# A change to a kernel

A Trainium2 kernel in raw Bass for eight cores. Each change is traced through the code before it is run; then its result is given, and at the end why.

## The inputs

From the reference program:

~~~python
D_MODEL = 2048
BATCH = 1
SEQ = 512
DEPTH = 1
DEC_BATCH = 8
DEC_SEQ = 16
PAST_LEN = 1024
CHUNK = 64
HEAD_DIM = 128
H_FOX = 8
H_BAND = 8
W_FOX = H_FOX * HEAD_DIM
W_BAND = H_BAND * HEAD_DIM
LEFT_CHUNKS = 8
BAND_CHUNKS = LEFT_CHUNKS + 1
BAND_WINDOW = LEFT_CHUNKS * CHUNK
REL_MAX = 128
Q_BLOCK = 128
N_KEYS = 128
N_EXPERTS = N_KEYS * N_KEYS
PEER_HEADS = 8
PEER_TOPK = 16
PEER_QDIM = 256
PEER_HALF = PEER_QDIM // 2
PEER_BLOCK = 128
EPS = 1e-6
FORGET_BIAS = 3.0
ADA_SCALE = 0.5
C_IN = 3 * W_FOX + H_FOX + 3 * W_BAND + 2 * D_MODEL
kernel_name = 'fox_band_peer_adaln_streaming_step'
_drawn_inputs = setup_inputs
def setup_inputs(seed: int = 0) -> dict:
    key = jax.random.key(seed)
    ks = jax.random.split(key, 24)
    nrm = lambda k, shape, s: jax.random.normal(k, shape, jnp.float32) * s
    band_len = min(BAND_WINDOW, PAST_LEN)
    return {
        'x_prompt': nrm(ks[0], (BATCH, SEQ, D_MODEL), 1.0),
        'x_sample': nrm(ks[1], (DEC_BATCH, DEC_SEQ, D_MODEL), 1.0),
        'c_prompt': nrm(ks[2], (BATCH, D_MODEL), 1.0),
        'c_sample': nrm(ks[3], (DEC_BATCH, D_MODEL), 1.0),
        'cache_fox_k': nrm(ks[4], (DEPTH, DEC_BATCH, PAST_LEN, H_FOX, HEAD_DIM), 1.0),
        'cache_fox_v': nrm(ks[5], (DEPTH, DEC_BATCH, PAST_LEN, H_FOX, HEAD_DIM), 1.0),
        'cache_fox_logf': jax.nn.log_sigmoid(FORGET_BIAS + nrm(ks[6], (DEPTH, DEC_BATCH, PAST_LEN, H_FOX), 1.0)),
        'cache_band_k': nrm(ks[7], (DEPTH, DEC_BATCH, band_len, H_BAND, HEAD_DIM), 1.0),
        'cache_band_v': nrm(ks[8], (DEPTH, DEC_BATCH, band_len, H_BAND, HEAD_DIM), 1.0),
        'w_ada': nrm(ks[9], (DEPTH, D_MODEL, 6 * D_MODEL), ADA_SCALE * D_MODEL ** -0.5),
        'b_ada': nrm(ks[10], (DEPTH, 6 * D_MODEL), 0.01),
        'norm_mix': 1.0 + nrm(ks[11], (DEPTH, D_MODEL), 0.01),
        'norm_ffn': 1.0 + nrm(ks[12], (DEPTH, D_MODEL), 0.01),
        'w_in': nrm(ks[13], (DEPTH, D_MODEL, C_IN), D_MODEL ** -0.5),
        'b_forget': FORGET_BIAS + nrm(ks[14], (DEPTH, H_FOX), 0.5),
        'rel_bias': nrm(ks[15], (DEPTH, H_BAND, 2 * REL_MAX + 1), 0.5),
        'w_branch_fox': nrm(ks[16], (DEPTH, W_FOX, D_MODEL), W_FOX ** -0.5),
        'w_branch_band': nrm(ks[17], (DEPTH, W_BAND, D_MODEL), W_BAND ** -0.5),
        'w_out': nrm(ks[18], (DEPTH, D_MODEL, D_MODEL), D_MODEL ** -0.5),
        'w_query': nrm(ks[19], (DEPTH, D_MODEL, PEER_HEADS * PEER_QDIM), D_MODEL ** -0.5),
        'sub_keys': nrm(ks[20], (DEPTH, PEER_HEADS, 2, N_KEYS, PEER_HALF), PEER_HALF ** -0.5),
        'expert_u': nrm(ks[21], (DEPTH, N_EXPERTS, D_MODEL), D_MODEL ** -0.5),
        'expert_v': nrm(ks[22], (DEPTH, N_EXPERTS, D_MODEL), 1.0),
        'norm_final': 1.0 + nrm(ks[23], (D_MODEL,), 0.01),
    }
def setup_inputs(seed=0):
    import zlib
    import numpy as np
    out = dict(_drawn_inputs(seed))
    spreads = {}
    factors = {'cache_fox_logf': 13.344,
     'cache_band_k': 2.686,
     'norm_mix': 5.972,
     'norm_ffn': 11.108,
     'rel_bias': 2.801,
     'norm_final': 33.128}
    for name, (base, spread) in spreads.items():
        noise = np.random.default_rng([zlib.crc32(name.encode()), seed]).standard_normal(out[name].shape)
        drawn = base * np.exp(spread * noise) if base else spread * noise
        out[name] = __import__('jax').numpy.asarray(drawn.astype(out[name].dtype))
    for name, factor in factors.items():
        out[name] = (out[name] * factor).astype(out[name].dtype)
    return out
~~~

## The kernel

This version passes the check below. Parts that the changes do not touch are left out, as marked.

~~~python
from contextlib import ExitStack
import numpy as np
import concourse.bass as bass
from concourse import mybir
F32 = mybir.dt.float32
F32R = mybir.dt.float32r
U32 = mybir.dt.uint32
ALU = mybir.AluOpType
ACT = mybir.ActivationFunctionType
AX = mybir.AxisListType
P = 128
CORES = 8
D = 2048
DC = D // P
# ... lines 15 to 20 left out
H, HD = 8, 128
PAIRS = H // 2
# ... lines 23 to 26 left out
WIDE = 512
NBLK = D // WIDE
# ... lines 29 to 32 left out
NKEY, TOPK = 128, 16
NEXP = NKEY * NKEY
ADA_BLOCKS = 6 * NBLK
ADA_FIRST = 2 * NBLK
ADA_EARLY = ADA_FIRST + 1
ADA_LATE = ADA_BLOCKS - 2
TILE = 1024
KPT = TILE // WIDE
RAW, SPLIT = 8, 3
# ... lines 42 to 44 left out
class Chip:
    def __init__(self, nc, ctx):
        self.nc, self.ctx = nc, ctx
        self.psum = ctx.enter_context(nc.psum_tensor("psum", [P, 8 * WIDE], F32))
# ... lines 49 to 56 left out
    def sem(self, name):
        return self.nc.alloc_semaphore(name=name)
    def bank(self, b, n=1):
        return self.psum[:, b * WIDE:(b + n) * WIDE]
# ... lines 61 to 76 left out
class WeightStream:
    def __init__(self, c, plan):
        self.c, self.plan = c, plan
        self.raw = c.sb("weight_raw", [P, RAW, TILE])
        self.hi = [c.sb(f"weight_hi{s}", [P, TILE], F32R) for s in range(SPLIT)]
        self.lo = [c.sb(f"weight_lo{s}", [P, TILE], F32R) for s in range(SPLIT)]
        self.loaded = [c.sem(f"weight_loaded{s}") for s in range(RAW)]
# ... lines 84 to 98 left out
    def past_splits(self, at, extra):
        left = sum(kind != "whole" for kind, _ in self.plan[:at]) + extra
        for n, (kind, _) in enumerate(self.plan):
            left -= kind != "whole"
            if left < 0:
                return min(n, at + RAW)
        return min(len(self.plan), at + RAW)
    def load(self, sp, until):
        while self.issued < min(until, len(self.plan)):
            n = self.issued
            if n >= RAW:
                before = n - RAW
                kind = self.plan[before][0]
                if kind == "whole":
                    sp.wait_ge(self.whole_used, self.count[before] + 1)
                else:
                    sp.wait_ge(self.divided[kind], self.cut[before] + 1)
            sp.dma_start(self.raw[:, n % RAW], self.plan[n][1]).then_inc(self.loaded[n % RAW], 16)
            self.issued += 1
    def round(self, act, until):
        while self.cut_hi < min(until, len(self.plan)):
# ... lines 120 to 124 left out
            act.wait_ge(self.loaded[n % RAW], 16 * (n // RAW + 1))
            if j >= SPLIT:
                act.wait_ge(self.split_used, j - SPLIT + 1)
            act.activation(self.hi[j % SPLIT][:], self.raw[:, n % RAW], ACT.Copy).then_inc(self.rounded, 1)
    def subtract(self, eng, who, until):
        while self.cut_lo[who] < min(until, len(self.plan)):
# ... lines 131 to 136 left out
            eng.tensor_tensor(self.lo[j % SPLIT][:], self.raw[:, n % RAW], self.hi[j % SPLIT][:].bitcast(F32),
# ... lines 138 to 144 left out
    def next_whole(self, pe):
        n = self.at
        self.at += 1
        pe.wait_ge(self.loaded[n % RAW], 16 * (n // RAW + 1))
        return self.raw[:, n % RAW]
def load_consts(c, inp, names):
    return {n: c.sb(f"const_{n}", list(inp[n].shape)) for n in names}
class Ada:
    def __init__(self, c, ws, k):
        self.c, self.ws, self.k = c, ws, k
        self.cond_act = k["cond"]
        self.rows = [c.sb(f"ada_rows{b}", [P, WIDE]) for b in range(2)]
        self.features = c.sb("ada_features", [P, ADA_FIRST * 4, 2])
        self.staged = c.sb("ada_staged", [OWN, WIDE])
        self.dram = c.nc.dram_tensor("ada_tokens", [ADA_BLOCKS - ADA_FIRST, OWN, WIDE], F32, kind="Internal").ap()
        self.rows_ready, self.cond_ready = c.sem("ada_rows_ready"), c.sem("cond_ready")
        self.stored = c.sem("ada_stored")
    def multiply_tile(self, pe, n, i):
# ... lines 163 to 166 left out
        for kk in range(KPT):
            chunk = i * KPT + kk
            q = chunk % 4
            mm = pe.matmul(bank[q * QUAD:(q + 1) * QUAD, :], self.cond_act[:, chunk, :], w[:, kk * WIDE:(kk + 1) * WIDE],
                           start=(chunk < 4), stop=(chunk >= DC - 4), skip_group_check=True)
        mm.then_inc(self.ws.whole_used, 1)
    def multiply(self, pe, n):
        for i in range(WIDE_TILES):
# ... lines 175 to 194 left out
    def keep(self, dve, n):
# ... lines 196 to 201 left out
        else:
            m = n - ADA_FIRST
            if n >= ADA_LATE:
                dve.tensor_copy(self.late[:, m * WIDE:(m + 1) * WIDE], a[0:OWN, :]).then_inc(c.out_read, 1)
# ... lines 206 to 210 left out
    def store(self, act, n, read):
        m = n - ADA_FIRST
        act.wait_ge(self.c.out_read, read)
        act.dma_start(self.dram[m], self.staged[:]).then_inc(self.stored, 16)
def first_stage(c, inp, ws, ada, k, xm_hi, xm_lo):
    nc = c.nc
    with ExitStack() as tmp:
# ... lines 218 to 222 left out
        small_in = c.sem("small_in")
# ... lines 224 to 227 left out
        first_tiles = ADA_EARLY * WIDE_TILES
        with nc.Block() as block:
            @block.sync
            def _(sp):
                ws.load(sp, RAW)
                for q in range(4):
                    sp.dma_start(x[:, 4 * q:4 * q + 4, :],
                                 inp["x_features"][4 * q:4 * q + 4].rearrange("k p t -> p k t")).then_inc(x_in[q], 16)
                ws.load(sp, first_tiles + RAW)
            @block.scalar
            def _(act):
                for name, buf in k.items():
                    act.dma_start(buf[:], inp[name]).then_inc(small_in, 16)
                act.wait_ge(small_in, 16 * len(k))
# ... lines 242 to 270 left out
            def _(pe):
                pe.wait_ge(small_in, 16 * len(k))
                pe.wait_ge(ada.cond_ready, 1)
                for n in range(ADA_FIRST):
# ... lines 275 to 277 left out
                    if n == NBLK - 1:
# ... lines 279 to 293 left out
            def _(dve):
                dve.wait_ge(small_in, 16 * len(k))
                for n in range(ADA_FIRST):
# ... lines 297 to 299 left out
                    if n == NBLK - 1:
# ... lines 301 to 334 left out
def wide_tile(ws, pe, out, x_hi, x_lo, i, tiles):
    w_hi, w_lo = ws.next_split(pe)
    for kk in range(KPT):
        chunk, at = i * KPT + kk, slice(kk * WIDE, (kk + 1) * WIDE)
        pe.matmul(out, x_hi(chunk), w_hi[:, at], start=(chunk == 0), stop=False, skip_group_check=True)
        pe.matmul(out, x_hi(chunk), w_lo[:, at], start=False, stop=False, skip_group_check=True)
        mm = pe.matmul(out, x_lo(chunk), w_hi[:, at], start=False, stop=(chunk == tiles * KPT - 1), skip_group_check=True)
    mm.then_inc(ws.split_used, 1)
def whole_product(ws, pe, out, x, tiles):
    for i in range(tiles):
        w = ws.next_whole(pe)
        for kk in range(KPT):
            chunk = i * KPT + kk
            mm = pe.matmul(out, x(chunk), w[:, kk * WIDE:(kk + 1) * WIDE], start=(chunk == 0),
                           stop=(chunk == tiles * KPT - 1), skip_group_check=True)
# ... lines 350 to 363 left out
WIDE_TILES = DC // KPT
def second_schedule():
    steps = [("forget",), ("query", 0), ("forget_turn",), ("query", 1), ("forget_sum",), ("query", 2), ("query", 3)]
    ada = [(n, i) for n in range(ADA_EARLY, ADA_LATE) for i in range(WIDE_TILES)]
    gate = [(g, i) for g in range(2 * NBLK) for i in range(WIDE_TILES)]
    turns, stores = [], []
    def some_ada(count):
# ... lines 371 to 376 left out
        for n, i in ada[:count]:
            steps.append(("ada", n, i))
            if i == WIDE_TILES - 1:
                turns.append(n)
        del ada[:count]
    def some_gate(count):
        for g, i in gate[:count]:
            steps.append(("gate", g, i))
            if i == WIDE_TILES - 1:
# ... lines 386 to 408 left out
    last = 2 * PAIRS - 1
    for step in (("scores", last), ("turn_v", last), ("turn", last), ("s_scores", 1), ("values", last), ("s_vrows", 1),
# ... lines 411 to 416 left out
def tiles_of_step(step):
    return {"forget": 2, "query": WIDE_TILES, "kv": 2, "ada": 1, "gate": 1}.get(
        step[0], (8, 4)[step[1]] if step[0] in ("s_scores", "s_values") else 0)
def second_stage(c, inp, ws, ada, k, xm_hi, xm_lo, y_t, gate_rows, proj, logf_out):
# ... lines 421 to 423 left out
    with ExitStack() as tmp:
        sb = lambda name, shape, dt=F32: c.sb(name, shape, dt, tmp)
        q_rows = sb("q_rows", [OWN, 2, WIDE])
# ... lines 427 to 436 left out
        staged = sb("gate_staged", [OWN, WIDE])
# ... lines 438 to 462 left out
        with nc.Block() as block:
            @block.sync
            def _(sp):
                ws.load(sp, ws.mix_from + RAW)
            @block.gpsimd
            def _(pool):
                pool.memset(q_pad[:], 0.0).then_inc(zeroed, 1)
                ws.subtract(pool, "pool", ws.mix_from)
            @block.tensor
            def _(pe):
                kv_slot, probs = {}, {}
                own = lambda buf: lambda i: buf[:, i, 0:OWN]
                for step in steps:
# ... lines 476 to 493 left out
                    elif name == "query":
                        a, _ = c.take_slot(pe)
                        wide_product(ws, pe, a[0:OWN, :], own(xm_hi), own(xm_lo), WIDE_TILES)
# ... lines 497 to 504 left out
                    elif name == "gate":
# ... lines 506 to 508 left out
                        wide_tile(ws, pe, c.bank(7)[0:OWN, :], own(xm_hi), own(xm_lo), i, WIDE_TILES)
                        if i == WIDE_TILES - 1:
# ... lines 511 to 566 left out
                    elif name == "s_scores":
# ... lines 568 to 570 left out
                        pe.wait_ge(ada.rows_ready, ADA_EARLY + sum(s[0] == "ada" for s in steps[:steps.index(step)]) // WIDE_TILES)
# ... lines 572 to 647 left out
            def _(act):
                act.dma_start(past_rows[:, 0:PAST], inp["cache_logf"]).then_inc(past_in, 16)
                act.dma_start(kv[:, 1, :, 0:TP], inp["cum_mask"]).then_inc(cum_in, 16)
                for b in range(2):
                    act.dma_start(bias[:, b, :], inp["band_bias"][b]).then_inc(bias_in[b], 16)
                at = ws.ada_from
                for step in steps:
# ... lines 655 to 669 left out
                    elif name == "scores":
# ... lines 671 to 673 left out
                        if step[1] == PAIRS - 1:
                            act.wait_ge(exped, i + 1)
                            act.dma_start(k["mask"][:], inp["band_mask"]).then_inc(mask_in, 16)
                        elif PAIRS <= step[1] < 2 * PAIRS - 2:
                            b = step[1] % 2
                            act.dma_start(bias[:, b, :], inp["band_bias"][step[1] - PAIRS + 2]).then_inc(bias_in[b], 16)
                        elif step[1] == 2 * PAIRS - 1:
                            act.dma_start(s_bias[:, 0:L[1]], inp["sample_bias"]).then_inc(s_bias_in, 16)
                    elif name == "gate_store":
                        act.wait_ge(gate_read, step[1] + 1)
                        act.dma_start(gate_rows[step[1]], staged[:]).then_inc(gate_stored, 16)
# ... lines 685 to 693 left out
                act.wait_ge(gate_stored, 16 * 2 * NBLK)
# ... lines 695 to 697 left out
            def _(dve):
# ... lines 699 to 710 left out
                for step in steps:
# ... lines 712 to 747 left out
                    elif name == "gate" and step[2] == WIDE_TILES - 1:
# ... lines 749 to 753 left out
                    elif name == "kv":
                        p, m = step[1], step[2]
                        a, b = c.full_slot(dve)
                        if m == 0 and p >= 2:
                            dve.wait_ge(kv_stored[p % 2], 16 * (p // 2))
                        r, h = head(p, m % 2)
                        dve.tensor_copy(new[:, r, m // 2, h, :], a[:, 0:TS])
                        dve.tensor_copy(kv[:, p % 2, m, 0:HALF], a[:, 0:HALF])
                        read(dve.tensor_copy(kv[:, p % 2, m, HALF:T], b[:, 0:HALF]))
                    elif name == "ada" and step[2] == WIDE_TILES - 1:
                        ada.copy(dve, step[1])
                    elif name == "ada_turn":
                        ada.keep(dve, step[1])
                    elif name == "scores":
                        softmax(place[step], c.bank(6), prob[:])
                    elif name == "turn_v":
                        slot = c.full_slot(dve)
                        for a in range(2):
                            op = dve.tensor_copy(v_tok[:, a].rearrange("p t d -> p (t d)"), slot[a])
                        read(op)
                    elif name == "turn":
                        a, _ = c.full_slot(dve)
                        read(dve.tensor_copy(prob_t[:].rearrange("p t q -> p (t q)"), a))
                    elif name == "values":
                        r, h0 = head(step[1], 0)
                        a, _ = c.full_slot(dve)
                        read(dve.tensor_copy(y_t[:, r, h0:h0 + 2, TS:OWN], a[:, 0:2 * CH].rearrange("p (a t) -> p a t", t=CH)))
                    elif name == "s_scores":
                        r = step[1]
                        dve.wait_ge(zeroed, 1)
                        dve.wait_ge(c.out_read, c.emptied)
                        dve.tensor_copy(q_pad[:, :, 0:TS], q_t[:, r * H:(r + 1) * H, 0:TS]).then_inc(pad_ready, 1)
                        softmax(place[step], c.bank(4, 3)[:, 0:L[r]], s_prob[:, 0:L[r]])
                    elif name == "s_vrows":
                        a, b = c.full_slot(dve)
                        dve.tensor_copy(v_rows[:, 0:512], a[0:TS, :])
                        read(dve.tensor_copy(v_rows[:, 512:1024], b[0:TS, :]))
                    elif name == "s_turn":
                        nk = past[step[1]] // P
                        a, b = c.full_slot(dve)
                        op = dve.tensor_copy(s_prob_t[:, 0:4, :].rearrange("p k q -> p (k q)"), a)
                        if nk == 8:
                            op = dve.tensor_copy(s_prob_t[:, 4:8, :].rearrange("p k q -> p (k q)"), b)
                        read(op)
                        a, _ = c.full_slot(dve)
                        read(dve.tensor_copy(s_prob_t[0:TS, nk, :], a[0:TS, 0:P]))
                    elif name == "s_values":
                        a, _ = c.full_slot(dve)
                        read(dve.tensor_copy(o_rows[:], a[:, 0:2 * HD]))
                    elif name == "s_back":
                        a, _ = c.full_slot(dve)
                        pairs_of = y_t[:, step[1], :, 0:TS].rearrange("p (g r) i -> p g r i", r=2)
                        for odd in range(2):
                            turned = a[:, odd * P:(odd + 1) * P].rearrange("p (g r i) -> p g r i", r=2, i=TS)
                            op = dve.tensor_copy(pairs_of[:, :, odd], turned[:, :, odd])
                        read(op)
def third_stage(c, inp, ws, ada, k, y_t, gate_rows, x_own, idx_t, gate_t, x_norm, ada_rows):
    nc = c.nc
    with ExitStack() as tmp:
        sb = lambda name, shape, dt=F32: c.sb(name, shape, dt, tmp)
        mixed = sb("mixed", [P, DC, OWN])
        merged = sb("merged", [OWN, D])
        square = sb("square", [OWN, D])
        part = square[:, 0:2 * WIDE].rearrange("t (b n) -> t b n", n=WIDE)
        gain = sb("gain_rows", [OWN, D])
        col = sb("norm_cols", [OWN, 3 + NBLK])
        q_rows = merged[:, 0:2 * WIDE].rearrange("t (b n) -> t b n", n=WIDE)
        q_t = sb("peer_q_t", [P, 2, 4, OWN])
        keys = sb("sub_keys", [P, 2 * H, NKEY])
        top = sb("top_keys", [OWN, H, 2, TOPK])
        top_at = sb("top_keys_at", [OWN, H, 2, TOPK], U32)
        top_atf = sb("top_keys_atf", [OWN, H, 2, TOPK])
        cand = square[:].rearrange("t (h a b) -> t h a b", h=H, a=TOPK)
        best = sb("best", [OWN, H, TOPK])
        best_at = sb("best_at", [OWN, H, TOPK], U32)
        rank_at = sb("rank_at", [OWN, 2, H, TOPK], U32)
        rank = sb("rank", [OWN, 2, H, TOPK])
        found = sb("found", [OWN, 3, H * TOPK])
        chosen = found[:].rearrange("t s (h a) -> t s h a", a=TOPK)
        most = sb("best_of_all", [OWN, H, 1])
# ... lines 834 to 840 stand in the diff
        def query_slot(eng, n, which):
            u = first_query + 3 * n + which
            eng.wait_ge(*c.full_at[u])
            return c.slot(u)[0]
        ada.late = ada_rows
# ... lines 846 to 860 stand in the diff
                for g in range(2 * NBLK):
                    a, _ = c.take_slot(pe)
                    r = g // NBLK
                    whole_product(ws, pe, a[0:OWN, :], lambda i: y_t[:, r, i, :], H // KPT)
                def turn_own(src, blocks_ready=None):
                    for half in range(2):
                        slot = c.take_slot(pe)
                        if blocks_ready:
                            pe.wait_ge(blocks_ready, (half + 1) * NBLK // 2)
                        for i in range(8):
                            mm = pe.transpose(slot[i // 4][:, (i % 4) * OWN:(i % 4 + 1) * OWN],
                                              src[:, (half * 8 + i) * P:(half * 8 + i + 1) * P], k["ident"][0:OWN, 0:OWN])
                        mm.then_inc(c.out_ready, 1)
                        c.count_fill()
                pe.wait_ge(c.out_read, c.filled)
                turn_own(merged)
                pe.wait_ge(c.out_read, c.filled)
                for n in range(NBLK):
                    a, _ = c.take_slot(pe)
# ... lines 880 to 886 stand in the diff
                    filled = c.filled
                    a, _ = c.take_slot(pe)
                    pe.wait_ge(c.out_read, filled)
                    for i in range(4):
                        mm = pe.transpose(a[:, i * OWN:(i + 1) * OWN], q_rows[:, n % 2, i * P:(i + 1) * P], k["ident"][0:OWN, 0:OWN])
                    mm.then_inc(c.out_ready, 1)
                    c.count_fill()
                    filled = c.filled
                    a, _ = c.take_slot(pe)
                    pe.wait_ge(c.out_read, filled)
                    for i in range(4):
                        mm = pe.matmul(a[0:OWN, i * P:(i + 1) * P], q_t[:, n % 2, i, :], keys[:, 4 * n + i, :], start=True, stop=True)
                    mm.then_inc(c.out_ready, 1)
                    c.count_fill()
                for n in range(ADA_LATE, ADA_BLOCKS):
                    ada.multiply(pe, n)
                pe.wait_ge(sem["found"], 1)
                a, _ = c.take_slot(pe)
                pe.transpose(a[:, 0:OWN], found[:, 0, :], k["ident"][0:OWN, 0:OWN]).then_inc(c.out_ready, 1)
                c.count_fill()
                pe.wait_ge(sem["found"], 2)
                a, _ = c.take_slot(pe)
                pe.transpose(a[:, 0:OWN], found[:, 2, :], k["ident"][0:OWN, 0:OWN]).then_inc(c.out_ready, 1)
                c.count_fill()
                for n in range(ADA_LATE, ADA_BLOCKS):
# ... lines 912 to 919 stand in the diff
                    act.activation(sig[:, 1, n * WIDE:(n + 1) * WIDE], x_own[:, n * WIDE:(n + 1) * WIDE], ACT.Square,
                                   accum_out=col[:, 3 + n:4 + n]).then_inc(sem["squares"], 1)
                act.wait_ge(sem["xn"], 1)
                act.activation(col[:, 1:2], col[:, 1:2], ACT.Sqrt).then_inc(sem["root"], 1)
                def exp_best(n):
                    act.wait_ge(sem["shifted"], n + 1)
                    act.activation(best[:, 2 * n:2 * n + 2], best[:, 2 * n:2 * n + 2], ACT.Exp).then_inc(sem["exp"], 1)
                for n in range(NBLK):
                    a = query_slot(act, n, 0)
                    act.activation(q_rows[:, n % 2, :], a[0:OWN, :], ACT.Copy).then_inc(c.out_read, 1)
                    a = query_slot(act, n, 1)
                    act.activation(q_t[:, n % 2], a[:, 0:4 * OWN].rearrange("p (i t) -> p i t", t=OWN),
                                   ACT.Copy).then_inc(c.out_read, 1)
                    a = query_slot(act, n, 2)
                    act.activation(score[:, 4 * n:4 * n + 4, :], a[0:OWN, :].rearrange("t (m k) -> t m k", k=NKEY),
                                   ACT.Copy).then_inc(c.out_read, 1)
                    if n:
                        exp_best(n - 1)
                exp_best(NBLK - 1)
            @block.vector
            def _(dve):
                def read(op):
                    op.then_inc(c.out_read, 1)
                def keep_turned():
                    for half in range(2):
                        slot = c.full_slot(dve)
                        for j in range(2):
                            at = slice(half * 8 + j * 4, half * 8 + j * 4 + 4)
                            op = dve.tensor_copy(mixed[:, at, :], slot[j][:, 0:4 * OWN].rearrange("p (i t) -> p i t", t=OWN))
                        read(op)
                for g in range(2 * NBLK):
                    r, at = g // NBLK, slice(g % NBLK * WIDE, (g % NBLK + 1) * WIDE)
                    a, _ = c.full_slot(dve)
                    dve.wait_ge(sem["gated"], r + 1)
                    if r == 0:
                        read(dve.tensor_tensor(merged[:, at], a[0:OWN, :], sig[:, r, at], ALU.mult))
                    else:
                        dve.tensor_tensor(part[:, g % 2], a[0:OWN, :], sig[:, r, at], ALU.mult).then_inc(sem["scaled"], 1)
# ... lines 958 to 965 stand in the diff
                    read(dve.tensor_tensor(part[:, n % 2], a[0:OWN, :], ada_rows[:, at], ALU.mult))
                    dve.wait_ge(c.out_read, c.emptied)
                    dve.tensor_tensor(x_own[:, at], x_own[:, at], part[:, n % 2], ALU.add).then_inc(sem["x2"], 1)
                scale_at = slice(2 * D, 3 * D)
                dve.scalar_tensor_tensor(out=gain[:], in0=ada_rows[:, scale_at], scalar=1.0, in1=gain[:],
                                         op0=ALU.add, op1=ALU.mult).then_inc(sem["scaled"], 1)
                dve.wait_ge(sem["squares"], NBLK)
                dve.tensor_reduce(col[:, 0:1], col[:, 3:3 + NBLK], AX.X, ALU.add).then_inc(sem["scaled"], 1)
                dve.wait_ge(sem["scaled"], NBLK + 2)
                dve.tensor_scalar(col[:, 1:2], col[:, 0:1], 1.0 / D, EPS, ALU.mult, ALU.add).then_inc(sem["xn"], 1)
                dve.wait_ge(sem["root"], 1)
                dve.reciprocal(col[:, 2:3], col[:, 1:2]).then_inc(sem["xn"], 1)
                dve.wait_ge(sem["xn"], 2)
                for first in range(0, NBLK, 2):
                    blocks = [slice(n * WIDE, (n + 1) * WIDE) for n in (first, first + 1)]
                    for at in blocks:
                        dve.scalar_tensor_tensor(out=x_norm[:, at], in0=x_own[:, at], scalar=col[:, 2:3], in1=gain[:, at],
                                                 op0=ALU.mult, op1=ALU.mult).then_inc(sem["xn"], 1)
                    for j, at in enumerate(blocks):
                        dve.wait_ge(sem["xn"], 2 + first + j + 1)
                        dve.tensor_tensor(x_norm[:, at], x_norm[:, at], ada_rows[:, D + at.start:D + at.stop],
                                          ALU.add).then_inc(sem["modulated"], 1)
                keep_turned()
                done = [0]
                def after(op):
                    op.then_inc(sem["step"], 1)
                    done[0] += 1
                    dve.wait_ge(sem["step"], done[0])
                def retrieve(n):
                    heads = range(2 * n, 2 * n + 2)
                    hs = slice(2 * n, 2 * n + 2)
                    lists = [(h, s) for h in heads for s in range(2)]
                    for h, s in lists:
                        op = dve.max(top[:, h, s, 0:8], score[:, 2 * h + s, :])
                    after(op)
                    for h, s in lists:
                        dve.max_index(top_at[:, h, s, 0:8], top[:, h, s, 0:8], score[:, 2 * h + s, :])
                        op = dve.match_replace(rest[:, 2 * h + s, :], top[:, h, s, 0:8], score[:, 2 * h + s, :], LOWEST)
                    after(op)
                    for h, s in lists:
                        op = dve.max(top[:, h, s, 8:16], rest[:, 2 * h + s, :])
                    after(op)
                    for h, s in lists:
                        op = dve.max_index(top_at[:, h, s, 8:16], top[:, h, s, 8:16], rest[:, 2 * h + s, :])
                    after(op)
                    grid = [OWN, 2, TOPK, TOPK]
                    dve.tensor_copy(top_atf[:, hs], top_at[:, hs])
                    after(dve.tensor_tensor(cand[:, hs], top[:, hs, 0, :].unsqueeze(3).broadcast_to(grid),
                                            top[:, hs, 1, :].unsqueeze(2).broadcast_to(grid), ALU.add))
                    flat = cand.rearrange("t h a b -> t h (a b)")
                    crest = rest.rearrange("t (h c) n -> t h (c n)", c=2)
                    for h in heads:
                        op = dve.max(best[:, h, 0:8], flat[:, h, :])
                    after(op)
                    for h in heads:
                        dve.max_index(best_at[:, h, 0:8], best[:, h, 0:8], flat[:, h, :])
                        op = dve.match_replace(crest[:, h, :], best[:, h, 0:8], flat[:, h, :], LOWEST)
                    after(op)
                    for h in heads:
                        op = dve.max(best[:, h, 8:16], crest[:, h, :])
                    after(op)
                    for h in heads:
                        op = dve.max_index(best_at[:, h, 8:16], best[:, h, 8:16], crest[:, h, :])
                    dve.tensor_copy(most[:, hs, :], best[:, hs, 0:1])
                    after(op)
                    dve.tensor_scalar(rank_at[:, 0, hs], best_at[:, hs], 4, None, ALU.logical_shift_right)
                    after(dve.tensor_scalar(rank_at[:, 1, hs], best_at[:, hs], TOPK - 1, None, ALU.bitwise_and))
                    dve.tensor_tensor(best[:, hs], best[:, hs], most[:, hs, :].broadcast_to([OWN, 2, TOPK]),
                                      ALU.subtract).then_inc(sem["shifted"], 1)
                    after(dve.tensor_copy(rank[:, :, hs], rank_at[:, :, hs]))
                    for s in range(2):
                        after(dve.tensor_tensor(cand[:, hs], k["iota"][0:OWN, :].unsqueeze(1).unsqueeze(1).broadcast_to(grid),
                                                rank[:, s, hs].unsqueeze(3).broadcast_to(grid), ALU.is_equal))
                        after(dve.tensor_tensor(cand[:, hs], cand[:, hs], top_atf[:, hs, s, :].unsqueeze(2).broadcast_to(grid),
                                                ALU.mult))
                        after(dve.tensor_reduce(chosen[:, s, hs, :], cand[:, hs], AX.X, ALU.add))
                for n in range(NBLK):
                    c.emptied = first_query + 3 * (n + 1)
                    dve.wait_ge(c.out_read, c.emptied)
                    retrieve(n)
                dve.scalar_tensor_tensor(out=found[:, 0, :], in0=found[:, 0, :], scalar=float(NKEY), in1=found[:, 1, :],
                                         op0=ALU.mult, op1=ALU.add).then_inc(sem["found"], 1)
                dve.wait_ge(sem["exp"], NBLK)
# ... lines 1049 to 1060 left out
def expert_stage(c, inp, ws, ada_rows, k, x_own, idx_t, gate_t, x_norm, y_out):
    nc = c.nc
    with ExitStack() as tmp:
# ... lines 1064 to 1072 left out
        col = sb("final_cols", [OWN, 3 + NBLK])
# ... lines 1074 to 1078 left out
        with nc.Block() as block:
            @block.sync
            def _(sp):
                sp.dma_start(gain, inp["norm_final"].broadcast_to([OWN, D])).then_inc(gain_in, 16)
                for i, half in enumerate((slice(0, D // 2), slice(D // 2, D))):
                    sp.wait_ge(done, 4 + i)
                    sp.dma_start(y_out[:, half], x_norm[:, half]).then_inc(stored, 16)
                sp.wait_ge(stored, 32)
            @block.gpsimd
            def _(pool):
                for buf in (x_hi, x_lo):
                    pool.memset(buf[:].bitcast(F32), 0.0).then_inc(cleared, 1)
                for i in range(2 * OWN):
# ... lines 1092 to 1097 left out
                    table = inp["expert_u"] if i < OWN else inp["expert_v"]
# ... lines 1099 to 1103 left out
            def _(pe):
                pe.wait_ge(x_split, 2)
                for t in range(OWN):
# ... lines 1107 to 1110 left out
                    for n in range(NBLK):
                        out, at = c.bank(4 * (t % 2) + n), slice(n * WIDE, (n + 1) * WIDE)
# ... lines 1113 to 1117 left out
                for t in range(OWN):
# ... lines 1119 to 1121 left out
                    for n in range(NBLK):
                        mm = pe.matmul(c.bank(n)[g * QUAD:(g + 1) * QUAD, :], wide_w[:, t, :],
                                       rows[:, i % RING, n * WIDE:(n + 1) * WIDE], start=(t < GROUPS),
                                       stop=(t >= OWN - GROUPS), skip_group_check=True)
                    mm.then_inc(summed, 1)
                for n in range(NBLK):
                    pe.wait_ge(copied, n + 1)
                    pe.matmul(c.bank(4 + n)[0:OWN, :], k["ungroup"][:], sums[:, n * WIDE:(n + 1) * WIDE], start=True,
                              stop=True).then_inc(joined, 1)
            @block.scalar
            def _(act):
# ... lines 1133 to 1140 left out
                for n in range(NBLK):
                    act.wait_ge(added, n + 1)
                    at = slice(n * WIDE, (n + 1) * WIDE)
                    act.activation(square[:, at], x_own[:, at], ACT.Square, accum_out=col[:, 3 + n:4 + n]).then_inc(square_done, 1)
# ... lines 1145 to 1147 left out
            def _(dve):
# ... lines 1149 to 1167 left out
                blocks = [slice(n * WIDE, (n + 1) * WIDE) for n in range(NBLK)]
                for n, at in enumerate(blocks):
                    dve.tensor_copy(sums[:, at], c.bank(n)).then_inc(copied, 1)
                for n, at in enumerate(blocks):
                    dve.wait_ge(joined, n + 1)
                    dve.tensor_tensor(square[:, at], c.bank(4 + n)[0:OWN, :], ada_rows[:, 3 * D + n * WIDE:3 * D + (n + 1) * WIDE],
                                      ALU.mult).then_inc(copied, 1)
                    dve.wait_ge(copied, NBLK + n + 1)
                    dve.tensor_tensor(x_own[:, at], x_own[:, at], square[:, at], ALU.add).then_inc(added, 1)
                dve.wait_ge(square_done, NBLK)
                dve.tensor_reduce(col[:, 0:1], col[:, 3:3 + NBLK], AX.X, ALU.add).then_inc(done, 1)
# ... lines 1179 to 1184 left out
                for half in (slice(0, D // 2), slice(D // 2, D)):
                    dve.scalar_tensor_tensor(out=x_norm[:, half], in0=x_own[:, half], scalar=col[:, 2:3], in1=gain[:, half],
# ... lines 1187 to 1189 left out
def build(nc, inp, proj, logf, y_out):
    with ExitStack() as ctx:
        c = Chip(nc, ctx)
        plan = [("whole", inp["w_ada"][i]) for i in range(ADA_EARLY * WIDE_TILES)]
        counts = {"ada": ADA_EARLY * WIDE_TILES}
# ... lines 1195 to 1197 left out
        last_tile = {n: (n + 1) * WIDE_TILES - 1 for n in range(ADA_EARLY)}
        whole = ADA_EARLY * WIDE_TILES
        for step in second_schedule():
# ... lines 1201 to 1203 left out
            if step[0] in ("s_scores", "s_values"):
                tiles = inp[("fox", "band")[step[1]] + ("_k" if step[0] == "s_scores" else "_v")]
# ... lines 1206 to 1210 left out
            plan += [(kind, inp[array][at + i]) for i in range(n)]
# ... lines 1212 to 1215 left out
        mix_from = len(plan)
        for array in ("w_branch", "w_out", "w_peer_query"):
            plan += [("whole", inp[array][i]) for i in range(inp[array].shape[0])]
            whole += inp[array].shape[0]
        for n in range(ADA_LATE, ADA_BLOCKS):
            plan += [("whole", inp["w_ada"][n * WIDE_TILES + i]) for i in range(WIDE_TILES)]
            whole += WIDE_TILES
            last_tile[n] = whole - 1
        k = load_consts(c, inp, CONSTS)
        ws = WeightStream(c, plan)
        ws.ada_from, ws.mix_from = ada_from, mix_from
        ada = Ada(c, ws, k)
        ada.last_tile, ada.turned_slot = last_tile, {}
        gate_rows = nc.dram_tensor("gate_rows", [2 * NBLK, OWN, WIDE], F32, kind="Internal").ap()
        y_t = c.sb("mixer_out", [P, 2, H, OWN])
        with ExitStack() as tokens:
            xm_hi, xm_lo = (c.sb(f"xm_{n}", [P, DC, T], F32R, tokens) for n in ("hi", "lo"))
            first_stage(c, inp, ws, ada, k, xm_hi, xm_lo)
            second_stage(c, inp, ws, ada, k, xm_hi, xm_lo, y_t, gate_rows, proj, logf)
        x_own, x_norm = c.sb("x_own", [OWN, D]), c.sb("x_norm", [OWN, D])
        ada_rows = c.sb("ada_rows", [OWN, (ADA_BLOCKS - ADA_FIRST) * WIDE])
        idx_t, gate_t = c.sb("expert_index", [P, OWN], U32), c.sb("expert_gate", [P, OWN])
        third_stage(c, inp, ws, ada, k, y_t, gate_rows, x_own, idx_t, gate_t, x_norm, ada_rows)
        expert_stage(c, inp, ws, ada_rows, k, x_own, idx_t, gate_t, x_norm, y_out)
def wide_tiles(w):
    d, n = w.shape
    return np.ascontiguousarray(w.reshape(d // P // KPT, KPT, P, n // WIDE, WIDE).transpose(3, 0, 2, 1, 4)).reshape(-1, P, TILE)
# ... lines 1243 to 1246 left out
def shared_layout(a):
# ... lines 1248 to 1276 left out
    return {
        "w_ada": wide_tiles(a["w_ada"][0]),
        "b_first": feature_major(b_ada[:2 * D]), "b_late": np.ascontiguousarray(b_ada[2 * D:].reshape(-1, WIDE)),
# ... lines 1280 to 1287 left out
        "sub_keys": np.ascontiguousarray(a["sub_keys"][0].reshape(2 * H, NKEY, P).transpose(2, 0, 1)),
# ... lines 1289 to 1294 left out
def core_layout(a, core):
# ... lines 1296 to 1310 left out
    return {
        **caches,
        "x_features": np.ascontiguousarray(x.T.reshape(DC, P, T)),
        "x_own": np.ascontiguousarray(x[:OWN]),
# ... lines 1315 to 1320 left out
def kernel(**inputs):
# ... lines 1322 to 1327 left out
    inp = {n[3:]: nc.dram_tensor(n, v.shape, mybir.dt.from_np(v.dtype), kind="ExternalInput").ap()
# ... lines 1329 to 1332 left out
    build(nc, inp, proj, logf, y_out)
# ... lines 1334 to 1343 left out
~~~

## The check

Each version is built for the chip and then run in the instruction-level simulator with its race detector on. The run must end, and the outputs must be finite and agree with the reference within bounds. A version can fail by a data race, a semaphore race, a deadlock, NaN or inf, wrong values, a read of memory that it has not written, or a refusal by the build. The simulator fills memory that was never written with NaN and refuses most reads of bytes that still belong to an earlier tile.

## Change 1, to the kernel above

~~~diff
--- before.py
+++ after.py
@@ -834,7 +834,7 @@
         total = sb("gate_total", [OWN, 2, H])
         sig = sb("gate_sigmoid", [OWN, 2, D])
         score, rest = (sig[:, s, :].rearrange("t (m n) -> t m n", n=NKEY) for s in range(2))
-        small_in, gates_in, ada_in = c.sem("third_in"), c.sem("gates_in"), c.sem("ada_in")
+        small_in, keys_in, gates_in, ada_in = c.sem("third_in"), c.sem("sub_keys_in"), c.sem("gates_in"), c.sem("ada_in")
         sem = {n: c.sem(f"third_{n}") for n in ("gated", "scaled", "x2", "squares", "root", "xn", "modulated", "shifted", "step", "exp", "found")}
         end = len(ws.plan)
         first_query = c.emptied + 2 * NBLK + 2 + NBLK + 2
@@ -846,15 +846,21 @@
         with nc.Block() as block:
             @block.sync
             def _(sp):
+                branch, out = ws.mix_from + 2 * NBLK * H // KPT, ws.mix_from + 2 * NBLK * H // KPT + NBLK * WIDE_TILES
                 for r in range(2):
                     sp.dma_start(sig[:, r, :].rearrange("t (n c) -> t n c", c=WIDE),
                                  gate_rows[r * NBLK:(r + 1) * NBLK].rearrange("n t c -> t n c")).then_inc(gates_in, 16)
-                sp.dma_start(x_own[:], inp["x_own"]).then_inc(small_in, 16)
+                    ws.load(sp, ws.mix_from + (RAW, branch - ws.mix_from)[r])
                 early = ADA_LATE - ADA_FIRST
-                sp.dma_start(ada_rows[:, 0:early * WIDE].rearrange("t (n c) -> t n c", c=WIDE),
-                             ada.dram[0:early].rearrange("n t c -> t n c")).then_inc(ada_in, 16)
+                for first, last in ((0, NBLK), (NBLK, early)):
+                    sp.dma_start(ada_rows[:, first * WIDE:last * WIDE].rearrange("t (n c) -> t n c", c=WIDE),
+                                 ada.dram[first:last].rearrange("n t c -> t n c")).then_inc(ada_in, 16)
+                    if first == 0:
+                        sp.dma_start(x_own[:], inp["x_own"]).then_inc(small_in, 16)
+                        ws.load(sp, branch + RAW)
                 sp.dma_start(gain[:], inp["norm_ffn"].broadcast_to([OWN, D])).then_inc(small_in, 16)
-                sp.dma_start(keys[:], inp["sub_keys"]).then_inc(small_in, 16)
+                ws.load(sp, out)
+                sp.dma_start(keys[:], inp["sub_keys"]).then_inc(keys_in, 16)
                 ws.load(sp, end)
             @block.tensor
             def _(pe):
@@ -880,7 +886,7 @@
                     whole_product(ws, pe, a[0:OWN, :], lambda i: mixed[:, i, :], WIDE_TILES)
                 turn_own(x_norm, sem["modulated"])
                 pe.wait_ge(c.out_read, c.filled)
-                pe.wait_ge(small_in, 48)
+                pe.wait_ge(keys_in, 16)
                 for n in range(NBLK):
                     a, _ = c.take_slot(pe)
                     whole_product(ws, pe, a[0:OWN, :], lambda i: mixed[:, i, :], WIDE_TILES)
@@ -912,8 +918,8 @@
                     ada.turn(pe, n)
             @block.scalar
             def _(act):
-                act.wait_ge(gates_in, 32)
                 for r in range(2):
+                    act.wait_ge(gates_in, 16 * (r + 1))
                     act.activation(sig[:, r, :], sig[:, r, :], ACT.Sigmoid).then_inc(sem["gated"], 1)
                 for n in range(NBLK):
                     act.wait_ge(sem["x2"], n + 1)
@@ -958,8 +964,8 @@
                         dve.wait_ge(sem["scaled"], g % NBLK + 1)
                         read(dve.tensor_tensor(merged[:, at], merged[:, at], part[:, g % 2], ALU.add))
                 keep_turned()
-                dve.wait_ge(small_in, 48)
-                dve.wait_ge(ada_in, 16)
+                dve.wait_ge(small_in, 32)
+                dve.wait_ge(ada_in, 32)
                 for n in range(NBLK):
                     at = slice(n * WIDE, (n + 1) * WIDE)
                     a, _ = c.full_slot(dve)
~~~

### Trace

1. The diff, hunk by hunk.
 - Allocation: semaphore `keys_in` (named "sub_keys_in") is added beside `small_in`, `gates_in`, `ada_in`.
 - SP block: two bounds, `branch` and `out`. The two gate loads into `sig[:, r]` still increment `gates_in`, now with a `ws.load` after each. The `ada_rows` load is cut into blocks 0 to 4 and 4 to `early`, both on `ada_in`. `x_own` moves between them, on `small_in`. `ws.load(sp, out)` comes before the `keys` load, which now increments `keys_in`.
 - PE: `pe.wait_ge(small_in, 48)` becomes `pe.wait_ge(keys_in, 16)`.
 - ACT: one wait for `gates_in` 32 becomes a wait for 16, then for 32, inside the r loop.
 - DVE: `small_in` 48 becomes 32; `ada_in` 16 becomes 32.

2. The bounds. KPT = 1024/512 = 2, NBLK = 4, H = 8, DC = 16, WIDE_TILES = 8. `branch` = mix_from + 2*4*8//2 = mix_from + 32. `out` = branch + 4*8 = mix_from + 64. In `third_stage` PE runs `whole_product` 8 times with `H // KPT` = 4 tiles, which is 32, then 4 times with 8 tiles, which is 32. These match the two segments. The tuple `(RAW, branch - ws.mix_from)[r]` gives 8 for r = 0 and 32 for r = 1.

3. Can SP stall before a load that another engine needs?
 - At r = 1 both gate loads are already issued when `ws.load(sp, mix_from + 32)` runs. The last tile, 31, needs tile 23 used, so PE must finish g = 5.
 - DVE frees those slots after `gated` 1 and 2, which depend only on the gate loads. Nothing there needs `ada_rows` or `x_own`.
 - `ws.load(sp, branch + RAW)` needs tile 31 used, which is g = 7. The same chain supplies it.
 - The second `ada_rows` part and `gain` are issued before `ws.load(sp, out)`. That call needs tile 55 used, the third w_out block. DVE gets past `small_in` 32 and `ada_in` 32 by then, since all four loads are already out.
 - `keys` follows at tile 64, and PE waits on it only after `turn_own(x_norm, ...)`, which needs no key. `ws.load(sp, end)` comes after. The printed waits form no cycle.

4. `small_in` and `keys_in`. Increments to `small_in` are now `x_own` and `gain`, 32 in all, and DVE waits for 32. Only the full total meets that wait, so both loads have landed. `keys_in` has one increment of 16 and one wait of 16, and ACT and DVE do not read `keys`. The lines at 1049 to 1060 are left out; no use there can be judged.

5. `ada_in`. Parts (0, 4) and (4, 14) cover early = ADA_LATE - ADA_FIRST = 22 - 8 = 14 blocks, the same range as before. `dve.wait_ge(ada_in, 32)` is again the complete total, so two loads sharing the semaphore do no harm here. The `ada.late` columns start at m = 14, outside both destinations.

6. `gates_in`. ACT now runs:
 - `act.wait_ge(gates_in, 16 * (r + 1))`, so 16 for r = 0 and 32 for r = 1;
 - `act.activation(sig[:, r, :], sig[:, r, :], ACT.Sigmoid)`.
 The question is whether a value of 16 proves that load r = 0 has landed. Both loads increment the same semaphore by 16, so this holds only if load 1 is issued after load 0 is complete.

7. What stands between the two loads on SP? Only `ws.load(sp, ws.mix_from + RAW)` at r = 0. In `load`, the loop is `while self.issued < min(until, len(self.plan))`. The second stage's SP block already ran `ws.load(sp, ws.mix_from + RAW)` on the same `ws`, and the plan reaches far past that, so `issued` is mix_from + 8. At r = 0 the loop makes zero trips: no DMA and no wait. Even a trip would have waited on `whole_used` or `divided`, never on `gates_in`. SP therefore issues load 1 directly behind load 0.

8. Does the SP queue order the two completions? The Trainium skill's page "DMA: Bandwidth & Descriptors" says that completion is not FIFO per issuing engine. It warns that with two DMAs in flight on one semaphore, a wait for the first DMA's total can pass on early increments of the second. Each load is split across engines that post separate increments of one. Some increments from load 0 plus some from load 1 can reach 16 while parts of `sig[:, 0]` are still unwritten.

9. Does another wait close it? Before this activation ACT waits on nothing else in the block, and no line makes SP wait for `gates_in` 16 between the loads. For r = 1 the value 32 is the full total, which is sound. The old wait for 32 before both activations had that same property for both halves. The passing code elsewhere takes a semaphore per load in flight where it wants partial progress: `x_in[q]`, `bias_in[b]`, `self.loaded[n % RAW]`. Here there is one semaphore for two.

10. Consequence. The wait for 16 can be met by increments of either load, so it does not name one producer. The sigmoid over `sig[:, 0]` is then unordered with load 0's writes, and the data hazard on `sig` follows from the semaphore fault. With benign timing the numbers could still agree.

11. Remaining checks. `gated` still counts 1 and 2, and DVE's `dve.wait_ge(sem["gated"], r + 1)` agrees with it. No SBUF is added, and one semaphore is small against the 256 on the core, of which some are reserved. Every moved DMA copies DRAM to SBUF as before, with the same shapes apart from the split range, so no operand rule changes.

12. Weighing. Deadlock, coverage of `ada_rows`, and the `small_in` and `keys_in` counts all close. What remains is the partial wait on `gates_in`, shared by two SP loads with no wait between them, on every build. The expected first failure is a semaphore race on `wait_ge(gates_in, 16)`. A data race on `sig[:, 0]` is the second reading of the same fault, and a pass remains possible only if the detector treats the two completions as ordered.

Verdict before the run: it fails with a semaphore race (chance of passing: 13 in 100).

### Result

The version failed with a semaphore race.

~~~text
SemaphoreRace: Activation (I-8212) waits for semaphore $156 gates_in >= 16, which can be met by SP (I-7534) (incremented it to 16) and also by SP (I-7535) (incremented it to 32): on hardware the wait may pass after either.
~~~

## Trying a fix

Steps 6 to 9 of the trace found this fault. I-7534 and I-7535 are the two SP gate loads, and I-8212 is ACT's first wait, `gates_in` >= 16. Each load needs its own semaphore, which keeps the early first sigmoid. The other shared counts, `small_in` 32 and `ada_in` 32, are full totals.

~~~diff
--- before.py
+++ after.py
@@ -835,5 +835,6 @@
         sig = sb("gate_sigmoid", [OWN, 2, D])
         score, rest = (sig[:, s, :].rearrange("t (m n) -> t m n", n=NKEY) for s in range(2))
-        small_in, keys_in, gates_in, ada_in = c.sem("third_in"), c.sem("sub_keys_in"), c.sem("gates_in"), c.sem("ada_in")
+        small_in, keys_in, ada_in = c.sem("third_in"), c.sem("sub_keys_in"), c.sem("ada_in")
+        gates_in = [c.sem(f"gates_in{r}") for r in range(2)]
         sem = {n: c.sem(f"third_{n}") for n in ("gated", "scaled", "x2", "squares", "root", "xn", "modulated", "shifted", "step", "exp", "found")}
         end = len(ws.plan)
@@ -850,5 +851,5 @@
                 for r in range(2):
                     sp.dma_start(sig[:, r, :].rearrange("t (n c) -> t n c", c=WIDE),
-                                 gate_rows[r * NBLK:(r + 1) * NBLK].rearrange("n t c -> t n c")).then_inc(gates_in, 16)
+                                 gate_rows[r * NBLK:(r + 1) * NBLK].rearrange("n t c -> t n c")).then_inc(gates_in[r], 16)
                     ws.load(sp, ws.mix_from + (RAW, branch - ws.mix_from)[r])
                 early = ADA_LATE - ADA_FIRST
@@ -920,5 +921,5 @@
             def _(act):
                 for r in range(2):
-                    act.wait_ge(gates_in, 16 * (r + 1))
+                    act.wait_ge(gates_in[r], 16)
                     act.activation(sig[:, r, :], sig[:, r, :], ACT.Sigmoid).then_inc(sem["gated"], 1)
                 for n in range(NBLK):
~~~

Each `gates_in[r]` has one producer and its wait asks for that producer's full 16, so either load may land first and `sig[:, r, :]` is complete before its sigmoid. The patch adds one semaphore and no SBUF. The segmented `ws.load` calls still form no cycle in the printed waits. The remaining risk is a fault that the first race hid, or a use of `gates_in` in a left-out line, which is unlikely. Chance of passing: 93 in 100.

The patched version passed the check.

The pass confirms that one semaphore per gate load removes the reported race, and shows no second fault behind it; the patched version was not run on a chip. The patch cures the fault and gives up no part of the change. "Each load needs its own semaphore" is too strong: an SP wait for the first load before the second is issued would also do. The forecast's "unlikely" was a guess at left-out lines. No other printed place needs mending.

## Why change 1 failed

A wait for part of a total proves a particular DMA complete only where no DMA other than those it is meant to count can supply any of that part. The message states this for the two loads, and the DMA page gives the cause: completion is not FIFO per issuing engine. Before the change both sigmoids stood behind a wait for 32, the full total.

By that page a run on a chip could be harmed: the sigmoid could read unlanded rows, and late rows could overwrite its result (not run).

The trace in hindsight. Steps 7 and 8 decided it, and both hold.

Step 8's "split across engines" rests on `OWN`, whose value is not printed. With fewer than 16 engines in use the sequencer posts the rest of the 16 at once, and the hazard remains.

The data hazard on `sig` of step 10, which step 12 calls a data race, was not reported. The patched version keeps the `keys_in`, `small_in` and `ada_in` counts and the order of the `ws.load` calls. Its pass settles the doubts of steps 3 to 5 for the simulator only, the left-out lines of step 4 included.

To carry over. When a wait for the full total of several DMAs is cut into partial waits, check that each partial value can come only from the DMAs it is meant to count. Either those DMAs have their own semaphore, or every later DMA on the shared one is issued only after that partial wait has passed or after the counted DMAs have completed.
